# A change to a kernel

A Trainium2 kernel in Tile. Each change is traced through the code before it is run; then its result is given, and at the end why.

## The inputs

From the reference program:

~~~python
D_MODEL = 1024
BATCH = 1
SEQ = 256
DEPTH = 2
D_MIX = D_MODEL
HEAD_DIM = 64
RET_HEADS = 4
RET_WIDTH = RET_HEADS * HEAD_DIM
RET_CHUNK = 128
ROPE_BASE = 10000.0
NSA_HEADS = 8
NSA_KV_HEADS = 2
NSA_GROUP = NSA_HEADS // NSA_KV_HEADS
NSA_WIDTH = NSA_HEADS * HEAD_DIM
NSA_KV_WIDTH = NSA_KV_HEADS * HEAD_DIM
CMP_LEN = 32
CMP_STRIDE = 16
SEL_LEN = 64
N_SELECT = 16
WINDOW = 512
NSA_QBLOCK = 64
N_BRANCH = 3
FORCE_SCORE = 1.0e4
LRU_WIDTH = D_MIX - RET_WIDTH - NSA_WIDTH
LRU_BLOCKS = 4
LRU_BLOCK_DIM = LRU_WIDTH // LRU_BLOCKS
CONV_WIDTH = 4
LRU_C = 8.0
DEEPNORM_ALPHA = (2.0 * DEPTH) ** 0.25
DEEPNORM_BETA = (8.0 * DEPTH) ** -0.25
LN_EPS = 1e-5
IN_SIZES = (RET_WIDTH,) * 4 + (NSA_WIDTH,) + (NSA_KV_WIDTH,) * 6 + (NSA_WIDTH, NSA_HEADS * N_BRANCH, LRU_WIDTH, LRU_WIDTH)
D_IN = sum(IN_SIZES)
IN_SPLIT_POINTS = tuple(int(v) for v in np.cumsum(IN_SIZES)[:-1])
N_MIXERS = 2
DSW_GROUPS = ((128, 1), (512, 4), (2048, 16))
DSW_N_GROUPS = len(DSW_GROUPS)
def setup_inputs(seed=0):
    out = dict(first_inputs(seed))
    for name, value in second_inputs(seed + 1).items():
        if name != "x":
            out[name + "_2"] = value
    return out
def setup_inputs(seed=0):
    import zlib
    import numpy as np
    out = dict(_drawn_inputs(seed))
    spreads = {}
    factors = {'nsa_cmp_pos': 4.6,
     'lru_conv_b': 4.727,
     'lru_b_a': 8.0,
     'lru_b_x': 8.0,
     'norm_mix_2': 6.167,
     'norm_ffn_2': 3.516,
     'a_q_gain_2': 8.0,
     'a_k_gain_2': 8.0,
     'b_q_gain_2': 8.0,
     'b_k_gain_2': 8.0}
    for name, (base, spread) in spreads.items():
        noise = np.random.default_rng([zlib.crc32(name.encode()), seed]).standard_normal(out[name].shape)
        drawn = base * np.exp(spread * noise) if base else spread * noise
        out[name] = __import__('jax').numpy.asarray(drawn.astype(out[name].dtype))
    for name, factor in factors.items():
        out[name] = (out[name] * factor).astype(out[name].dtype)
    return out
~~~

## The kernel

This version passes the check below. Parts that the changes do not touch are left out, as marked.

~~~python
import math
from contextlib import ExitStack
import numpy as np
import concourse.bass as bass
import concourse.tile as tile
from concourse import mybir
F32 = mybir.dt.float32
F32R = mybir.dt.float32r
AF = mybir.ActivationFunctionType
OP = mybir.AluOpType
AX = mybir.AxisListType
S, D, DEPTH, DFF = 256, 1024, 2, 4096
ALPHA = (2.0 * DEPTH) ** 0.25
LN_EPS, RMS_EPS = 1e-5, 1e-6
NEG = -1e30
BIG = 3.0e38
NSA_C0 = 1024
REL_BUCKETS, REL_MAX = 32, 2048
def _pair(c0):
    return np.concatenate([np.r_[c0 + 64 * r:c0 + 64 * r + 64, c0 + 64 * (4 + r):c0 + 64 * (4 + r) + 64]
                           for r in range(4)])
def _chunks():
    r8 = list(range(8))
    halves = (r8[:4], r8[4:])
    ng, nq = _pair(2304), _pair(1024)
# ... lines 26 to 64 left out
CHUNKS = _chunks()
# ... lines 66 to 69 left out
W_TOTAL = _o
T_COS, T_SIN, T_NSIN = 0, 64, 128
T_VT, T_CM, T_DEC, T_MASK, T_BD = 192, 240, 272, 1296, 1552
T_N = 1560
P_POS, P_CW, P_CB, P_BA, P_BX, P_LAM, P_GAIN, P_G = 0, 128, 144, 148, 152, 156, 160, 164
P_N = 196
def _wrow(name, l, r):
    if name == "w_out" and 2 <= r < 6:
        return _pair(256)[(r - 2) * 128:(r - 1) * 128]
    return np.arange(r * 128, r * 128 + 128)
def _pack_weights(inp):
    w = np.empty(W_TOTAL, np.float32)
    for k, (a, l, rows, cols) in CHUNKS.items():
        off, nk, n = OFFS[k]
        m = 64 * nk * n
        for i in range(2):
            r = np.stack([_wrow(a, l, x) for x in rows[i * nk // 2:(i + 1) * nk // 2]], axis=1)
            w[off + i * m:off + i * m + m] = np.asarray(inp[a])[l][r.reshape(-1)][:, cols].reshape(-1)
    return w
# ... lines 89 to 116 left out
def _bucket(dist):
    n = np.maximum(dist, 0)
    nf = np.maximum(n, 1).astype(np.float32)
    half = REL_BUCKETS // 2
    large = half + (np.log(nf / np.float32(half)) / np.float32(math.log(REL_MAX / half))
                    * np.float32(REL_BUCKETS - half)).astype(np.int32)
    return np.where(n < half, n, np.minimum(large, REL_BUCKETS - 1))
def _onehot():
    m = np.arange(256)
    parts = [(2 * (127 - m) + 1, 1, 128), (2 * (127 - m), 1, 128), (2 * (127 - m) - 1, 1, 128),
             (2 * (127 - m), 4, 512), (2 * (127 - m), 16, 2048), (255 - np.arange(384), 1, 2048)]
    cols = []
    for d, dilation, window in parts:
        o = np.zeros((33, len(d)), np.float32)
        ok = (d >= 0) & (d <= window) & (d % dilation == 0)
        o[np.where(ok, _bucket(d), 32), np.arange(len(d))] = 1.0
        cols.append(o)
    return np.concatenate(cols, axis=1)
# ... lines 135 to 178 left out
    def __init__(self, halves, per, n):
        self.halves, self.per, self.n = halves, per, n
    def of(self, k, part):
        i, j = divmod(k, self.per)
        return self.halves[i][part][:, j * self.n:(j + 1) * self.n]
    def h(self, k):
        return self.of(k, 0)
    def l(self, k):
        return self.of(k, 1)
BANKS = {"acc": 2, "o": 1, "s": 3, "t": 2}
OUT_TAGS = ('acc', 'acc', 'o', 't')
EARLY = (0,)
HYB = [
    ("s A1.0 A1.1 turn.1 turn.0 ksw tab A3.0 A3.1 kvc cmp nq0 A2.0 lx A2.1 nq1 br.1 br.0 ret brt.1 brt.0 "
     "conv1 retn conv0 a2.1 rett a3.0 a1.1 ng0 lg a0.1 a3.1 lru ng1 O0.0 y1 a2.0 a1.0 y3 a0.0 y2 O1.0 O2.0 "
     "x O0.1 [ O3.0 S0 O2.1 O1.1 R0.0 O3.1 R0.1 ] S1 R1.0 R1.1"),
    ("A1.0 A3.0 A1.1 kvc nq1 nq0 A3.1 A2.0 turn.0 A2.1 turn.1 cmp ret retn ksw br.0 br.1 brt.0 a3.0 a0.0 "
     "brt.1 a2.0 rett a0.1 [ ng0 ] a1.0 a1.1 lx conv1 conv0 lg lru y2 a2.1 ng1 a3.1 O0.0 O2.0 y3 O3.0 y1 "
     "O1.0 O2.1 x S0 O1.1 O0.1 R0.0 O3.1 S1 R0.1 R1.0 R1.1")]
DSW = ("k0.0 b0 q0.0 b1 b3 q0.1 k0.1 q1.0 v0.0 v0.1 k1.0 k1.1 b2 q1.1 q3.0 q3.1 q2.0 v1.0 v1.1 q2.1 a0.1 "
    "k2.0 a0.0 a1.1 v2.0 k2.1 k3.0 k3.1 a1.0 v2.1 a2.0 v3.0 a2.1 v3.1 a3.0 a3.1 O0.0 [ O1.0 O1.1 R0.1 "
    "R0.0 O0.1 R1.0 R1.1 ]")
MOBA = ("b0 b1 q1.0 q0.0 q1.1 v1 a1.0.0 q0.1 v0 a1.0.1 a1.1.1 b2 q2.0 a0.1.1 a1.1.0 a0.0.0 a0.1.0 q2.1 a0.0.1 "
    "q3.0 v2 a2.0.1 a2.0.0 q3.1 b3 v3 a2.1.0 a3.1.0 a2.1.1 O0.0 a3.0.0 a3.0.1 O2.0 O1.0 O3.0 a3.1.1 R0.0 "
    "O2.1 O1.1 O3.1 O0.1 [ R0.1 R1.0 ] R1.1")
FFN = " ".join(["E r U1 U2"] + [f"D{c}.0 D{c}.1" + (f" U{c + 3}" if c < 13 else "") for c in range(14)]
               + ["D14.0 D15.0 [ D14.1 R0.0 D15.1 R0.1 ] R1.0 R1.1"])
FFN = [FFN, FFN]
TLSIM = True
APART = (False, True)
LN_ACT = (False, False)
W_BUFS = 8
R_BUFS = 3
WARM = 48
E2_BUFS = 5
Y_BUFS = 4
QT_BUFS = 4
V_BUFS = 3
PR_BUFS = 4
PT_BUFS = 3
PR2_BUFS = 5
PT2_BUFS = 5
LONG_BUFS = 4
def body(ctx, tc, a, out, stop=None):
    nc = tc.nc
    V, A, T, G = nc.vector, nc.scalar, nc.tensor, nc.gpsimd
    wts = a["wts"]
    cst = ctx.enter_context(tc.tile_pool(name="cst", bufs=1))
    wp = ctx.enter_context(tc.tile_pool(name="wp", bufs=3))
    ap_ = ctx.enter_context(tc.tile_pool(name="act", bufs=1))
    sp = ctx.enter_context(tc.tile_pool(name="small", bufs=3))
    ctx1 = ctx.enter_context(ExitStack())
    one = ctx1.enter_context(tc.tile_pool(name="block1", bufs=1))
    ps = ctx.enter_context(tc.tile_pool(name="ps", bufs=4, space=bass.MemoryType.PSUM))
    dr = ctx.enter_context(tc.tile_pool(name="dr", bufs=1, space=bass.MemoryType.DRAM))
    def e2(name="e2"):
        return ap_.tile([128, 512], F32, name=name, tag="e2", bufs=E2_BUFS)
    def bank(tag, name):
        return ps.tile([128, 512], F32, name=name, tag=tag, bufs=BANKS[tag])
    def small(n, name):
        return sp.tile([128, n], F32, name=name, tag=name)
    def load_half(key, i, pieces=1):
        off, nk, n = OFFS[key]
        m = nk // 2 * n
        h = wp.tile([128, 1024], F32R, name="wh", tag="wh", bufs=W_BUFS)
        l = wp.tile([128, 1024], F32R, name="wl", tag="wl", bufs=W_BUFS)
        rt = wp.tile([128, 1024], F32, name="wr", tag="wr", bufs=R_BUFS)
        w = m // pieces
        for c in range(0, m, w):
            raw = rt[:, c:c + w]
            nc.sync.dma_start(raw, bass.AP(tensor=wts.tensor, offset=wts.offset + off + i * 128 * m + c,
                                           ap=[[m, 128], [1, w]]))
            split(h[:, c:c + w], l[:, c:c + w], raw)
        return h, l
    def load(key):
        off, nk, n = OFFS[key]
        return Chunk([load_half(key, i) for i in range(2)], nk // 2, n)
    def mm3(o, sh, sl, mh, ml, start, stop):
        T.matmul(o, sh, mh, start=start, stop=False)
        T.matmul(o, sh, ml, start=False, stop=False)
        T.matmul(o, sl, mh, start=False, stop=stop)
    def new_xT():
        return (ap_.tile([128, 8, S], F32R, name="xh", tag="xh"), ap_.tile([128, 8, S], F32R, name="xl", tag="xl"))
    def split(h, l, src):
        A.activation(h, src, AF.Copy)
        V.tensor_tensor(l, src, h.bitcast(F32), op=OP.subtract)
    zero = cst.tile([128, 128], mybir.dt.bfloat16, name="zero")
# ... lines 266 to 277 left out
    ident = cst.tile([128, 128], F32, name="ident")
    tab = one.tile([128, T_N], F32, name="tab")
    par = cst.tile([128, P_N], F32, name="par")
# ... lines 281 to 283 left out
    xn = [cst.tile([128, D], F32, name=f"xn{t}") for t in range(2)]
    rel = cst.tile([33, 24], F32, name="rel")
    mask = tab[:, T_MASK:T_MASK + 256]
    nhalf = cst.tile([128, 16], F32, name="nhalf")
    G.memset(nhalf, -0.5)
    bias_d = dr.tile([8, 1280], F32, name="bias_d")
    bias_m = dr.tile([16, 384], F32, name="bias_m")
    sp4 = cst.tile([128, 4], F32, name="sp4")
    nsp4 = cst.tile([128, 4], F32, name="nsp4")
    hb = cst.tile([128, 8], F32, name="hb")
    gains = cst.tile([128, 2], F32, name="gains")
    def behind(dst, src):
        G.tensor_copy(dst[:1, :1], src[:1, :1])
    def tables(src):
        behind(tab[:, T_DEC:], src)
        nc.sync.dma_start(tab[:, T_DEC:], a["tab"][:, 128 + T_DEC:])
    def setup():
        lam = par[:, P_LAM:P_LAM + 4]
        V.tensor_scalar(hb, par[:, P_BA:P_BA + 8], 0.5, None, op0=OP.mult)
        nlam, e, z, z2, s_ = (small(4, n) for n in ("nlam", "lame", "lamz", "lamz2", "lams"))
        V.tensor_scalar(nlam, lam, -1.0, None, op0=OP.mult)
        V.tensor_tensor(e, lam, nlam, op=OP.min)
        A.activation(e, e, AF.Exp)
        V.tensor_scalar(z, e, 2.0, None, op0=OP.add)
        V.reciprocal(z, z)
        V.tensor_tensor(z, z, e, op=OP.mult)
        V.tensor_tensor(z2, z, z, op=OP.mult)
# ... lines 311 to 314 left out
        V.tensor_tensor(s_, s_, z, op=OP.mult)
        V.tensor_scalar(nlam, nlam, 0.0, 4.0, op0=OP.max, op1=OP.mult)
        V.scalar_tensor_tensor(sp4, s_, 8.0, nlam, op0=OP.mult, op1=OP.add)
# ... lines 318 to 322 left out
    def biases(_):
        nc.sync.dma_start(rel, a["rel"])
        for c, n, h, m, dst in ((0, 512, 0, 8, bias_d[:, :512]), (512, 256, 0, 8, bias_d[:, 512:768]),
# ... lines 326 to 333 left out
            nc.sync.dma_start(dst, b_sb[:m, :n])
    def bias_rows(dst, src, row):
        n, w = dst.shape[1:]
        step = src.shape[1] if w == 256 else 256
        src = src[row:row + 1, :]
        for b in range(4):
            nc.sync.dma_start(dst[32 * b:32 * b + 32],
                              bass.AP(tensor=src.tensor, offset=src.offset + 96 - 32 * b,
                                      ap=[[1, 32], [step, n], [1, w]]))
        V.stream_shuffle(dst, dst, [31 - i for i in range(32)])
    def a_proj(chunks, out_, t, parity=False):
        ks = [(c, k) for c in chunks for k in range(2 * c.per)]
        q = slice(t, S, 2) if parity else slice(t * 128, t * 128 + 128)
        for i, (c, k) in enumerate(ks):
            mm3(out_, xh[:, i, q], xl[:, i, q], c.h(k), c.l(k), i == 0, i == len(ks) - 1)
    def b_proj(c, j, o):
        for k in range(8):
            q = slice(j * 128, j * 128 + 128)
            T.matmul(o, c.h(k)[:, q], xh[:, k], start=k == 0, stop=False)
            T.matmul(o, c.h(k)[:, q], xl[:, k], start=False, stop=False)
            T.matmul(o, c.l(k)[:, q], xh[:, k], start=False, stop=k == 7)
    def b_pair(key, name):
        c = load(key)
        o = bank("acc", name)
        for j in range(2):
            b_proj(c, j, o[:, j * 256:(j + 1) * 256])
        return o
    def rpow(o, v, n):
        G.tensor_tensor(o, v, nhalf[:, :n], op=OP.pow)
    def new_y():
        return (ap_.tile([128, 2, S], F32R, name="yh", tag="yh", bufs=Y_BUFS),
                ap_.tile([128, 2, S], F32R, name="yl", tag="yl", bufs=Y_BUFS))
    def accumulators():
        x = [bank(t, "o") for t in OUT_TAGS]
        return [x[:2], x[2:]]
    def out_steps(keys, ys):
# ... lines 370 to 385 left out
        return os_, {f"O{i}.{t}": (lambda i=i, t=t: part(i, t)) for i in range(n) for t in range(2)}
    def run(steps, order):
        with ExitStack() as s:
            for x in order.split():
                if x == "[":
                    s.enter_context(tc.manual_schedule(engines={T.engine}))
                elif x == "]":
                    s.close()
                else:
                    steps.pop(x)()
        assert not steps, steps
    def softmax_unit(scores, width, adds, gate=None, apart=False):
        ng = len(adds)
        pr = pool.tile([128, 512], F32, name="pr", tag="pr", bufs=PR_BUFS if pool is one else PR2_BUFS)
        nm, dn = small(4, "anm"), small(4, "adn")
        groups = [slice(i * width, i * width + width) for i in range(ng)]
        c, i, s0, s, row = 0, 0, 0, None, None
        for q, *ops, n in scores:
            if s is None or (apart and q.base_partition() != row):
                s, s0, row = bank("s", "as"), c, q.base_partition()
            if len(ops) == 1:
                T.matmul(s[:, c - s0:c - s0 + n], q, ops[0], start=True, stop=True)
            else:
                mm3(s[:, c - s0:c - s0 + n], q, *ops, True, True)
            c += n
            while i < ng and groups[i].stop <= c:
                x, y, m = pr[:, groups[i]], s[:, groups[i].start - s0:groups[i].stop - s0], adds[i]
                if len(m.shape) == 3:
                    x, y = (z.rearrange("p (b c) -> p b c", b=2) for z in (x, y))
                V.tensor_tensor_reduce(x, y, m, -1.0, BIG, OP.add, OP.min, nm[:, i:i + 1])
                i += 1
        for i, g in enumerate(groups):
            A.activation(pr[:, g], pr[:, g], AF.Exp, scale=-1.0, bias=nm[:, i:i + 1], accum_out=dn[:, i:i + 1])
        V.reciprocal(dn[:, :ng], dn[:, :ng])
        if gate is not None:
            V.tensor_tensor(dn[:, :ng], dn[:, :ng], gate, op=OP.mult)
        for i, g in enumerate(groups):
            V.tensor_scalar(pr[:, g], pr[:, g], dn[:, i:i + 1], None, op0=OP.mult)
        pt = pool.tile([128, 512], F32, name="pt", tag="pt", bufs=PT_BUFS if pool is one else PT2_BUFS)
        tp = bank("t", "atp")
        for j in range(0, c, 128):
            T.transpose(tp[:, j:j + 128], pr[:, j:j + 128], ident)
        A.activation(pt[:, :c], tp[:, :c], AF.Copy)
        return pt
    pool = one
    def hybrid(l, nxt, before):
        nonlocal xh, xl
        ys = [new_y() for _ in range(4)]
        qkT = one.tile([128, 4, S], F32, name="qkT", tag="qkT", bufs=1)
        qh, ql = (one.tile([128, 4, S], F32R, name=n, tag=n, bufs=1) for n in ("qh", "ql"))
        kh, kl = (one.tile([128, 2, S], F32R, name=n, tag=n, bufs=1) for n in ("kh", "kl"))
        v = one.tile([128, 2, 256], F32, name="nv", tag="nv", bufs=1)
        rv = one.tile([128, 2, 256], F32, name="rv", tag="rv", bufs=1)
        rg, vcb, *att = (one.tile([128, 2, S], F32, name=n, tag="long", bufs=LONG_BUFS)
                         for n in ("rg", "vcb", "att", "att"))
        vcb = vcb.rearrange("p k s -> p (k s)")
        pcT = one.tile([128, S], F32, name="pcT", tag="pcT", bufs=1)
        kch, kcl = (one.tile([128, 32], F32R, name=n, tag=n, bufs=1) for n in ("kch", "kcl"))
        mem, w, gate = {}, {}, [None] * 2
        if l == 0:
            w["A1"] = first
        def proj(n, t, cols):
            if n not in w:
                w[n] = [load((n, l, i)) for i in (0, 1)]
            o = bank("acc", n + "o")
            a_proj(w[n], o[:, :cols], t)
            return o
# ... lines 453 to 464 left out
        def turned(t):
            t1 = mem.pop(("rot", t))
            tp = bank("t", "rtp")
            for j in range(4):
                T.transpose(tp[:, j * 128:(j + 1) * 128], t1[:, j * 128:(j + 1) * 128], ident)
            A.activation(qkT[:, :, t * 128:t * 128 + 128], tp.rearrange("p (j s) -> p j s", j=4), AF.Copy)
        def ret_values(t):
            o = proj("A2", t, 512)
            A.activation(rv[:, t], o[:, :256], AF.Copy)
            A.activation(rg[:, t], o[:, 256:], AF.Tanh, scale=0.5)
            V.scalar_tensor_tensor(rg[:, t], rg[:, t], 1.0, o[:, 256:], op0=OP.add, op1=OP.mult)
        def nsa_values(t):
            o = proj("A3", t, 280)
            A.activation(v[:, t], o[:, :256], AF.Copy)
            g = gate[t] = small(24, "gate")
            A.activation(g, o[:, 256:280], AF.Tanh, scale=0.5)
            V.scalar_tensor_tensor(g, g, 1.0, tab[:, T_VT + 24 * t:T_VT + 24 * t + 24], op0=OP.add, op1=OP.mult)
        def cmp_rows():
            cw = mem["cw"] = []
            for kv in range(2):
                cw.append(one.tile([128, 1024], F32, name="cw", tag="big", bufs=2))
# ... lines 486 to 489 left out
            for j in range(2):
                t2 = e2("t2")
                pos = par[:, P_POS + 64 * l + 32 * j:P_POS + 64 * l + 32 * j + 32].rearrange("p (b c) -> p b c", b=2)
                for g in range(2):
                    ks = o[g * 64:g * 64 + 64, j * 256:(j + 1) * 256]
                    for b in range(2):
                        src = bass.AP(tensor=ks.tensor, offset=ks.offset + b, ap=[ks.ap[0], [2, 16], [16, 15]])
                        V.tensor_tensor(t2[b * 64:b * 64 + 64, :480].rearrange("p (c g n) -> p c g n", g=2, n=15)[:, :, g],
                                        src, pos[g * 64:g * 64 + 64, b, :, None].to_broadcast([64, 16, 15]), op=OP.add)
                t2s.append(t2)
        def keys():
            o = b_pair(("B", l, "ksw"), "ksw")
            split(*(x.rearrange("p b s -> p (b s)") for x in (kh, kl)), o)
        def queries(i):
            o = b_pair(("B", l, f"nq{i}"), "nq")
            hi, lo = (x[:, 2 * i:2 * i + 2].rearrange("p j s -> p (j s)") for x in (qh, ql))
            A.activation(hi, o, AF.Copy, scale=0.125)
            V.scalar_tensor_tensor(lo, o, 0.125, hi.bitcast(F32), op0=OP.mult, op1=OP.subtract)
        def ret_sums():
# ... lines 509 to 536 left out
        def ret_turned():
            yn = mem.pop("yn")
            ytp = bank("t", "ytp")
            for t in range(2):
                for j in range(2):
                    T.transpose(ytp[:, j * 256 + t * 128:j * 256 + t * 128 + 128],
                                yn[:, t * 256 + j * 128:t * 256 + j * 128 + 128], ident)
            split(ys[0][0], ys[0][1], ytp.rearrange("p (k s) -> p k s", k=2))
        def compress():
# ... lines 546 to 548 left out
                for kv in range(2):
                    T.matmul(cps[kv * 64:kv * 64 + 64, :30], cw[kv][:, i * 64:i * 64 + 64],
                             t2s[kv][:, i * 30:(i + 1) * 30], start=i == 0, stop=i == 15)
            vcT = one.tile([64, 128], F32, name="vcT", tag="vcT", bufs=1)
            kcb = one.tile([128, 32], F32, name="kcb", tag="kcb", bufs=1)
            G.memset(kcb, 0.0)
            G.memset(vcT, 0.0)
            V.tensor_copy(kcb[:64, 0:15], cps[:64, 0:15])
            V.tensor_copy(kcb[64:, 16:31], cps[:64, 15:30])
# ... lines 558 to 564 left out
        def branch(t):
# ... lines 566 to 569 left out
            pc = mem["pc", t] = one.tile([128, 8, 16], F32, name="pc", tag="pc", bufs=2)
# ... lines 571 to 582 left out
        def branch_turned(t):
            pc = mem.pop(("pc", t))
            pcp = bank("t", "pcp")
            T.transpose(pcp[:, :128], pc.rearrange("p h n -> p (h n)"), ident)
            A.activation(pcT[:, t * 128:t * 128 + 128], pcp[:, :128], AF.Copy)
        def attention(r, t):
            n = 128 * (t + 1)
            q = slice(t * 128, t * 128 + 128)
            hs = range(2)
            sg = [tuple(x[64 * g:64 * g + 64, r, q] for x in (qh, ql))
                  + tuple(x[64 * g:64 * g + 64, :, :n] for x in (kh, kl)) + (2 * n,) for g in hs]
            m = mask[:, 256 - n:]
            if t == 0:
                gt = gate[0].rearrange("p (g r b) -> p g r b", g=2, r=4)[:, :, r, 1:]
                pt = softmax_unit(sg, n, [m] * 4, gt, APART[0])
                pts = [pt[:, :256], pt[:, 256:512]]
            else:
                pts = [softmax_unit(sg[g:g + 1], n, [m] * 2, gate[1][:, 3 * (4 * g + r) + 1:3 * (4 * g + r) + 3])
                       for g in hs]
            op = bank("o", "nop")
            T.matmul(op[:, :128], vcb[:, r * 128:(r + 1) * 128], pcT[:, q], start=True, stop=False)
            for b in range(2):
                for j in range(t + 1):
# ... lines 606 to 610 left out
        def lru_rows():
            bdw = mem["bdw"] = one.tile([128, 512], F32, name="bdw", tag="long", bufs=LONG_BUFS)
            nc.sync.dma_start(bdw, a["bd"][:, l * 512:l * 512 + 512])
            o = b_pair(("B", l, "lx"), "lx")
            lxp = mem["lxp"] = one.tile([128, 2, 260], F32, name="lxp", tag="lxp", bufs=1)
            G.memset(lxp[:, :, :4], 0.0)
            A.activation(lxp[:, :, 4:], o.rearrange("p (j s) -> p j s", j=2), AF.Copy)
            mem["xc"], mem["la"], mem["lt"], mem["li"] = (
                one.tile([128, 512], F32, name=n, tag="lru", bufs=4) for n in ("xc", "la", "lt", "li"))
# ... lines 620 to 638 left out
        def lru():
            xc, la, lt, li = (mem[n] for n in ("xc", "la", "lt", "li"))
            a2 = e2("a2")
            A.activation(a2, la, AF.Square)
            V.scalar_tensor_tensor(lt, a2, 1.0, lt, op0=OP.add, op1=OP.mult)
            A.activation(lt, lt, AF.Sqrt, scale=0.25)
            V.scalar_tensor_tensor(li, li, 1.0, xc, op0=OP.add, op1=OP.mult)
            V.tensor_tensor(li, li, lt, op=OP.mult)
            for j in range(2):
                q = slice(j * 256, j * 256 + 256)
                V.tensor_tensor_scan(lt[:, q], la[:, q], li[:, q], 0.0, op0=OP.mult, op1=OP.add)
        def silu2(n):
            o = b_pair(("B", l, n), n)
            th = mem[n] = one.tile([128, 512], F32, name=n + "t", tag="gt", bufs=3)
            A.activation(th, o, AF.Tanh, scale=0.5)
            V.scalar_tensor_tensor(th, th, 1.0, o, op0=OP.add, op1=OP.mult)
        def gated(n, i):
            th, (yh, yl) = mem.pop(n), (x.rearrange("p k s -> p (k s)") for x in ys[i])
            if i == 1:
                V.scalar_tensor_tensor(th, mem["lt"], 0.5, th, op0=OP.mult, op1=OP.mult)
            else:
                V.tensor_tensor(th, th, att[i - 2].rearrange("p k s -> p (k s)"), op=OP.mult)
            split(yh, yl, th)
        def stats(t):
            if not gb:
                for nme in ("lng", "lnb"):
                    gb.append(one.tile([128, 1024], F32, name="lngb", tag="big", bufs=2))
# ... lines 666 to 689 left out
            mem["norm", t] = nm, rs, sub
        def norm(t, hf):
            q = halves[hf]
            nm, rs, sub = mem["norm", t]
            V.scalar_tensor_tensor(xn[t][:, q], xn[t][:, q], nm, gb[0][:, q], op0=sub, op1=OP.mult)
            V.scalar_tensor_tensor(xn[t][:, q], xn[t][:, q], rs, gb[1][:, q], op0=OP.mult, op1=OP.add)
            transposed(xT, t, hf, nxt)
        halves = [slice(hf * 512, hf * 512 + 512) for hf in range(2)]
        gb, xT = [], []
        os_, steps = out_steps([("O", l, i) for i in range(4)], ys)
        for t in range(2):
# ... lines 701 to 706 left out
            for r in range(4):
                steps[f"a{r}.{t}"] = lambda r=r, t=t: attention(r, t)
        steps |= {"kvc": cmp_rows, "ksw": keys, "ret": ret_sums, "retn": ret_norm, "rett": ret_turned,
                  "cmp": compress, "lx": lru_rows, "lru": lru, "lg": lambda: silu2("lg"),
                  "y1": lambda: gated("lg", 1), "x": lambda: before(att[0][:, 0])}
        if l == 0:
            steps |= {"tab": lambda: tables(kh.bitcast(F32)[:, 0]), "s": setup}
        run(steps, HYB[l])
        xh, xl = xT
    def transposed(xT, t, hf, gi):
        tp = bank("s", "xtp")
        for j in range(4):
            c = hf * 512 + j * 128
            T.transpose(tp[:, j * 128:j * 128 + 128], xn[t][:, c:c + 128], ident)
        h, l = (x[:, 4 * hf:4 * hf + 4, t * 128:t * 128 + 128] for x in xT)
        tv = tp.rearrange("p (j s) -> p j s", j=4)
        if gi is None:
            return split(h, l, tv)
        g = [par[:, P_G + 8 * gi + 4 * hf + j:P_G + 8 * gi + 4 * hf + j + 1] for j in range(4)]
        for j in range(4):
            A.activation(h[:, j], tv[:, j], AF.Copy, scale=g[j])
        for j in range(4):
            V.scalar_tensor_tensor(l[:, j], tv[:, j], g[j], h[:, j].bitcast(F32), op0=OP.mult, op1=OP.subtract)
    def rms(name):
        out_ = []
        for t in range(2):
            sq, ss, r = e2("sq"), small(2, name + "s"), small(1, name)
            for hf in range(2):
                A.activation(sq, xn[t][:, hf * 512:hf * 512 + 512], AF.Square, accum_out=ss[:, hf:hf + 1])
            V.tensor_tensor(r, ss[:, 0:1], ss[:, 1:2], op=OP.add)
            V.tensor_scalar(r, r, 1.0 / D, RMS_EPS, op0=OP.mult, op1=OP.add)
            rpow(r, r, 1)
            out_.append(r)
        return out_
    def head_norm(src, n, r, r2, name):
        ms, sq, o = small(n, name + "ms"), e2("qsq"), e2("qn")
        by = "p (h d) -> p h d"
        A.activation(o[:, :n * 64], src, AF.Copy)
        src = o[:, :n * 64]
        A.activation(sq[:, :n * 64], src, AF.Square)
        V.tensor_reduce(ms, sq[:, :n * 64].rearrange(by, d=64), axis=AX.X, op=OP.add)
        V.tensor_scalar(ms, ms, r2, RMS_EPS, op0=OP.mult, op1=OP.add)
        rpow(ms, ms, n)
        V.tensor_scalar(ms, ms, r, None, op0=OP.mult)
        V.tensor_tensor(o[:, :n * 64].rearrange(by, d=64), src.rearrange(by, d=64),
                        ms[:, :, None].to_broadcast([128, n, 64]), op=OP.mult)
        return o
    def squares(r, name):
        out_ = []
        for t in range(2):
            r2 = small(1, name)
            V.tensor_scalar(r2, r[t], r[t], 1.0 / 64, op0=OP.mult, op1=OP.mult)
            out_.append(r2)
        return out_
    def values(pairs, yh, yl):
        op = bank("o", "aop")
        n = len(pairs[0])
        for i in range(n):
            for hd in range(2):
                T.matmul(op[64 * hd:64 * hd + 64, :128], pairs[hd][i][0], pairs[hd][i][1], start=i == 0, stop=i == n - 1)
        split(yh, yl, op[:, :128])
    def residual_steps(os_, scale, gi):
        xT = []
        def add(t, hf):
            if gi is not None and not xT:
                xT.extend(new_xT())
# ... lines 773 to 782 left out
    def dsw(r, gi):
        nonlocal xh, xl
        ro = []
        def deviations():
            if not ro:
                o = bank("t", "ro")
                for t in range(2):
                    for u in range(2):
                        T.matmul(o[64 * t:64 * t + 64, u:u + 1], ident[:, u::2], r[t], start=True, stop=True)
                rp = small(2, "rp")
                A.activation(rp, o[:, :2], AF.Copy)
                ro.extend([rp[:, 0:1], rp[:, 1:2]])
            return ro
        r2 = squares(r, "r2")
        ys = [new_y() for _ in range(2)]
        mem = {}
        def biased(s):
            mem["b", s] = bias = pool.tile([128, 10, 128], F32, name="bias", tag="bias", bufs=2)
            bias_rows(bias, bias_d, 2 * s)
        def proj(n, s, t):
            if t == 0:
                mem["w", n, s] = [load(("d" + n, s, j)) for j in (0, 1)]
                mem[n, s] = (pool.tile([128, 2, 384], F32, name="dv", tag="v", bufs=V_BUFS) if n == "v" else
                             pool.tile([128, 4, S], F32, name=f"d{n}T", tag="qT", bufs=QT_BUFS))
            o = bank("acc", "d" + n)[:, :384]
            a_proj(mem["w", n, s], o, t, n == "v")
            dst = mem[n, s]
            if n == "v":
                return A.activation(dst[:, t], o, AF.Copy, scale=deviations()[t])
            x = head_norm(o, 6, r[t], r2[t], "d")
            tp = bank("t", "dtp")
            for j in range(3):
                T.transpose(tp[:, j * 128:j * 128 + 128], x[:, j * 128:j * 128 + 128], ident)
            A.activation(dst.rearrange("p g (u s) -> p g u s", u=2)[:, :3, :, t * 64:t * 64 + 64],
                         tp[:, :384].rearrange("p (j i u) -> p j u i", j=3, u=2),
                         AF.Copy, scale=gains[:, 0:1] if n == "q" else 1.0)
        def attend(s, t):
            bias, qT, kT, v = (mem[x, s] for x in "bqkv")
            yh, yl = ys[s // 2]
            q = slice(t * 128, t * 128 + 128)
            pairs = []
            for hd in range(2):
                b = slice(64 * hd, 64 * hd + 64)
                x = bias[:, 5 * hd:5 * hd + 5].rearrange("p b c -> p (b c)")
                x = bass.AP(tensor=x.tensor, offset=x.offset + 128 * (1 - t), ap=[x.ap[0], [256 + 128 * t, 2], [1, 256]])
                pt = softmax_unit([(qT[b, 0, q], kT[b, 0], 256), (qT[b, 1, q], kT[b, 1, q], 128),
                                   (qT[b, 2, q], kT[b, 2, q], 128)], 512, [x])
                pairs.append([(v[:, u, 128 * g + 64 * hd:128 * g + 64 * hd + 64], pt[:, 128 * j:128 * j + 128])
                              for j, (u, g) in enumerate(((0, 0), (1, 0), (t, 1), (t, 2)))])
            values(pairs, yh[:, s % 2, t::2], yl[:, s % 2, t::2])
        os_, steps = out_steps([("do", j) for j in range(2)], ys)
        for s in range(4):
            steps[f"b{s}"] = lambda s=s: biased(s)
            for t in range(2):
                steps |= {f"{n}{s}.{t}": lambda n=n, s=s, t=t: proj(n, s, t) for n in "qkv"}
                steps[f"a{s}.{t}"] = lambda s=s, t=t: attend(s, t)
        xT, more = residual_steps(os_, None, gi)
        run(steps | more, DSW)
        if xT:
            xh, xl = xT
    def moba(r, gi):
# ... lines 844 to 846 left out
        mem = {}
        def biased(s):
            mem["b", s] = bias = pool.tile([128, 4, 256], F32, name="mbias", tag="bias", bufs=2)
            bias_rows(bias, bias_m, 4 * s)
        def proj(s, t):
            if t == 0:
                mem["w", s] = [load(("mqk", s, j)) for j in (0, 1)]
                mem["q", s] = pool.tile([128, 4, S], F32, name="mqT", tag="qT", bufs=QT_BUFS)
            o = bank("acc", "mqk")
            a_proj(mem["w", s], o, t)
            qT = mem["q", s]
            x = head_norm(o, 8, r[t], r2[t], "m")
            tp = bank("t", "mtp")
            for j in range(4):
                T.transpose(tp[:, j * 128:j * 128 + 128], x[:, j * 128:j * 128 + 128], ident)
            tv = tp.rearrange("p (j s) -> p j s", j=4)
            q = slice(t * 128, t * 128 + 128)
            A.activation(qT[:, 0:2, q], tv[:, 0:2], AF.Copy, scale=gains[:, 1:2])
            A.activation(qT[:, 2:4, q], tv[:, 2:4], AF.Copy)
        def mv(s):
            v = mem["v", s] = pool.tile([128, 2, 384], F32, name="mv", tag="v", bufs=V_BUFS)
            c = load(("mv", s))
            o = bank("acc", "mv")
            for t in range(2):
                a_proj([c], o[:, t * 256:t * 256 + 256], t)
                A.activation(v[:, t, :256], o[:, t * 256:t * 256 + 256], AF.Copy, scale=r[t])
        def attend(s, p, t):
            bias, qT, v = (mem[x, s] for x in "bqv")
            yh, yl = ys[s]
            n = 128 * (t + 1)
            q = slice(t * 128, t * 128 + 128)
            pt = softmax_unit([(qT[64 * hd:64 * hd + 64, p, q], qT[64 * hd:64 * hd + 64, 2 + p, :n], n)
                               for hd in range(2)], n, [bias[:, 2 * p + hd, 256 - n:] for hd in range(2)],
                              None, APART[1])
            pairs = [[(v[:, j, 128 * p + 64 * hd:128 * p + 64 * hd + 64],
                       pt[:, hd * n + j * 128:hd * n + j * 128 + 128]) for j in range(t + 1)]
                     for hd in range(2)]
            values(pairs, yh[:, p, q], yl[:, p, q])
        os_, steps = out_steps([("mo", j) for j in range(4)], ys)
# ... lines 886 to 895 left out
    def ffn(i, gi):
        nonlocal xh, xl
        os_ = accumulators()
        hid, w2 = {}, {}
        def up(c):
            w = load(("f1", i, c))
            yh, yl = hid[c] = new_y()
            o = bank("s", "f1")
            for j in range(2):
                b_proj(w, j, o[:, j * 256:j * 256 + 256])
            z = e2("fz")
            A.activation(z, o, AF.Relu)
            V.tensor_tensor(z, z, z, op=OP.mult)
            split(yh.rearrange("p k s -> p (k s)"), yl.rearrange("p k s -> p (k s)"), z)
        def up_early(cs):
            ws = [load(("f1", i, c)) for c in cs]
            for c in cs:
                hid[c] = new_y()
            for t in range(2):
                q = slice(t * 128, t * 128 + 128)
                for c, w in zip(cs, ws):
                    o = bank("s", "f1")
                    a_proj([w], o[:, :256], t)
                    z = e2("fz")
                    A.activation(z[:, :256], o[:, :256], AF.Relu)
                    V.tensor_tensor(z[:, :256], z[:, :256], z[:, :256], op=OP.mult)
                    tp = bank("t", "ftp")
                    for j in range(2):
                        T.transpose(tp[:, j * 128:j * 128 + 128], z[:, j * 128:j * 128 + 128], ident)
                    split(hid[c][0][:, :, q], hid[c][1][:, :, q], tp[:, :256].rearrange("p (j s) -> p j s", j=2))
        def down(c, t):
            yh, yl = hid[c]
            w = w2[c]
            q = slice(t * 128, t * 128 + 128)
            for hf in range(2):
                for k in range(2):
                    x = slice(hf * 512, hf * 512 + 512)
                    mm3(os_[t][hf], yh[:, k, q], yl[:, k, q], w.h(k)[:, x], w.l(k)[:, x],
                        c == 0 and k == 0, c == 15 and k == 1)
        def down_step(c, t):
            if c not in w2:
                w2[c] = load(("f2", i, c))
            down(c, t)
        def norms():
            for x in rms("r"):
                q = small(1, "fr2")
                V.tensor_tensor(q, x, x, op=OP.mult)
                r2.append(q)
        r2 = []
        xT, steps = residual_steps(os_, r2, gi)
        steps |= {"E": lambda: up_early(EARLY), "r": norms}
        steps |= {f"U{c}": lambda c=c: up(c) for c in range(16) if c not in EARLY}
        steps |= {f"D{c}.{t}": lambda c=c, t=t: down_step(c, t) for c in range(16) for t in range(2)}
        run(steps, FFN[i])
        if xT:
            xh, xl = xT
    def dump():
        for t in range(2):
            nc.sync.dma_start(out[t * 128:t * 128 + 128, :], xn[t])
    def load_x(src):
        for t in range(2):
            behind(xn[t], src)
            nc.sync.dma_start(xn[t], a["xn"][t])
# ... lines 959 to 962 left out
    if stop == 2:
        return dump()
    ctx1.close()
    pool = ctx.enter_context(tc.tile_pool(name="block2", bufs=1, reuse_waits="tile"))
    dsw(rms("r"), 1 if stop != 3 else None)
    if stop == 3:
        return
    ffn(0, 2 if stop != 4 else None)
    if stop == 4:
        return
    moba(rms("r"), 3 if stop != 5 else None)
    if stop == 5:
        return
    ffn(1, None)
def build(arrays, stop=None):
    import concourse.bacc as bacc
    nc = bacc.Bacc("TRN2", target_bir_lowering=False, num_devices=1)
    aps = {n: nc.dram_tensor("in_" + n, x.shape, mybir.dt.from_np(x.dtype), kind="ExternalInput").ap()
           for n, x in arrays.items()}
    out = nc.dram_tensor("out_0", (S, D), F32, kind="ExternalOutput").ap()
    with tile.TileContext(nc, schedule_with_timeline_sim=TLSIM) as tc:
        with ExitStack() as ctx:
            body(ctx, tc, aps, out, stop)
    return nc
def kernel(**inputs):
    from concourse.bass_utils import run_bass_kernel_spmd
    arrays = _pack(inputs)
    nc = build(arrays)
    r = run_bass_kernel_spmd(nc, [{"in_" + n: x for n, x in arrays.items()}], core_ids=[0])
    return r.results[0]["out_0"].reshape(1, S, D)
~~~

## The check

Each version is built for the chip and then run in the instruction-level simulator with its race detector on. The run must end, and the outputs must be finite and agree with the reference within bounds. A version can fail by a data race, a semaphore race, a deadlock, NaN or inf, wrong values, a read of memory that it has not written, or a refusal by the build. The simulator fills memory that was never written with NaN and refuses most reads of bytes that still belong to an earlier tile. Tile gives a tile its slot at its first write; tiles of one tag take their slots in the order in which the code first writes them, while other ready work may be reordered; a deadlock over slots is found when the kernel is built.

## Change 1, to the kernel above

~~~diff
--- before.py
+++ after.py
@@ -195,26 +195,24 @@
     ("A1.0 A3.0 A1.1 kvc nq1 nq0 A3.1 A2.0 turn.0 A2.1 turn.1 cmp ret retn ksw br.0 br.1 brt.0 a3.0 a0.0 "
      "brt.1 a2.0 rett a0.1 [ ng0 ] a1.0 a1.1 lx conv1 conv0 lg lru y2 a2.1 ng1 a3.1 O0.0 O2.0 y3 O3.0 y1 "
      "O1.0 O2.1 x S0 O1.1 O0.1 R0.0 O3.1 S1 R0.1 R1.0 R1.1")]
-DSW = ("k0.0 b0 q0.0 b1 b3 q0.1 k0.1 q1.0 v0.0 v0.1 k1.0 k1.1 b2 q1.1 q3.0 q3.1 q2.0 v1.0 v1.1 q2.1 a0.1 "
-    "k2.0 a0.0 a1.1 v2.0 k2.1 k3.0 k3.1 a1.0 v2.1 a2.0 v3.0 a2.1 v3.1 a3.0 a3.1 O0.0 [ O1.0 O1.1 R0.1 "
-    "R0.0 O0.1 R1.0 R1.1 ]")
-MOBA = ("b0 b1 q1.0 q0.0 q1.1 v1 a1.0.0 q0.1 v0 a1.0.1 a1.1.1 b2 q2.0 a0.1.1 a1.1.0 a0.0.0 a0.1.0 q2.1 a0.0.1 "
-    "q3.0 v2 a2.0.1 a2.0.0 q3.1 b3 v3 a2.1.0 a3.1.0 a2.1.1 O0.0 a3.0.0 a3.0.1 O2.0 O1.0 O3.0 a3.1.1 R0.0 "
-    "O2.1 O1.1 O3.1 O0.1 [ R0.1 R1.0 ] R1.1")
+DSW = ("b0 k0.0 q0.0 k0.1 q0.1 b1 k1.0 v0.0 k1.1 v0.1 q1.0 q1.1 a0.0 v1.0 a0.1 v1.1 k2.0 b2 k2.1 a1.0 q2.0 a1.1 "
+    "q2.1 v2.0 v2.1 k3.0 b3 k3.1 a2.0 q3.0 a2.1 q3.1 v3.0 v3.1 O0.0 a3.0 a3.1 [ O1.0 O0.1 R0.0 O1.1 R0.1 "
+    "R1.0 R1.1 ]")
+MOBA = ("b0 q0.0 b1 q0.1 v0 q1.0 a0.0.0 q1.1 a0.0.1 a0.1.1 v1 a0.1.0 b2 q2.0 a1.0.0 a1.1.1 q2.1 a1.0.1 v2 a1.1.0 "
+    "q3.0 b3 a2.0.0 a2.0.1 q3.1 a2.1.1 v3 a2.1.0 a3.0.0 O0.0 a3.1.0 O1.0 a3.0.1 O2.0 a3.1.1 O0.1 O3.0 O1.1 O2.1 [ R0.0 "
+    "O3.1 R0.1 R1.0 R1.1 ]")
 FFN = " ".join(["E r U1 U2"] + [f"D{c}.0 D{c}.1" + (f" U{c + 3}" if c < 13 else "") for c in range(14)]
                + ["D14.0 D15.0 [ D14.1 R0.0 D15.1 R0.1 ] R1.0 R1.1"])
 FFN = [FFN, FFN]
 TLSIM = True
-APART = (False, True)
 LN_ACT = (False, False)
 W_BUFS = 8
 R_BUFS = 3
 WARM = 48
 E2_BUFS = 5
 Y_BUFS = 4
-QT_BUFS = 4
 V_BUFS = 3
-PR_BUFS = 4
+PR_BUFS = 3
 PT_BUFS = 3
 PR2_BUFS = 5
 PT2_BUFS = 5
@@ -229,12 +227,19 @@
     sp = ctx.enter_context(tc.tile_pool(name="small", bufs=3))
     ctx1 = ctx.enter_context(ExitStack())
     one = ctx1.enter_context(tc.tile_pool(name="block1", bufs=1))
-    ps = ctx.enter_context(tc.tile_pool(name="ps", bufs=4, space=bass.MemoryType.PSUM))
+    ctxp = ctx.enter_context(ExitStack())
+    ps = ctxp.enter_context(tc.tile_pool(name="ps", bufs=4, space=bass.MemoryType.PSUM))
     dr = ctx.enter_context(tc.tile_pool(name="dr", bufs=1, space=bass.MemoryType.DRAM))
     def e2(name="e2"):
         return ap_.tile([128, 512], F32, name=name, tag="e2", bufs=E2_BUFS)
+    banks = BANKS
     def bank(tag, name):
-        return ps.tile([128, 512], F32, name=name, tag=tag, bufs=BANKS[tag])
+        return ps.tile([128, 512], F32, name=name, tag=tag, bufs=banks[tag])
+    def new_banks(use):
+        nonlocal ps, banks
+        ctxp.close()
+        ps = ctxp.enter_context(tc.tile_pool(name="ps", bufs=4, space=bass.MemoryType.PSUM, reuse_waits="tile"))
+        banks = use
     def small(n, name):
         return sp.tile([128, n], F32, name=name, tag=name)
     def load_half(key, i, pieces=1):
@@ -394,26 +399,17 @@
                 else:
                     steps.pop(x)()
         assert not steps, steps
-    def softmax_unit(scores, width, adds, gate=None, apart=False):
-        ng = len(adds)
+    def softmax_unit(scores, width, gate=None):
+        ng = len(scores)
         pr = pool.tile([128, 512], F32, name="pr", tag="pr", bufs=PR_BUFS if pool is one else PR2_BUFS)
         nm, dn = small(4, "anm"), small(4, "adn")
         groups = [slice(i * width, i * width + width) for i in range(ng)]
-        c, i, s0, s, row = 0, 0, 0, None, None
-        for q, *ops, n in scores:
-            if s is None or (apart and q.base_partition() != row):
-                s, s0, row = bank("s", "as"), c, q.base_partition()
-            if len(ops) == 1:
-                T.matmul(s[:, c - s0:c - s0 + n], q, ops[0], start=True, stop=True)
-            else:
-                mm3(s[:, c - s0:c - s0 + n], q, *ops, True, True)
-            c += n
-            while i < ng and groups[i].stop <= c:
-                x, y, m = pr[:, groups[i]], s[:, groups[i].start - s0:groups[i].stop - s0], adds[i]
-                if len(m.shape) == 3:
-                    x, y = (z.rearrange("p (b c) -> p b c", b=2) for z in (x, y))
-                V.tensor_tensor_reduce(x, y, m, -1.0, BIG, OP.add, OP.min, nm[:, i:i + 1])
-                i += 1
+        c = ng * width
+        for i, (y, m) in enumerate(scores):
+            x = pr[:, groups[i]]
+            if len(m.shape) == 3:
+                x = x.rearrange("p (b c) -> p b c", b=2)
+            V.tensor_tensor_reduce(x, y, m, -1.0, BIG, OP.add, OP.min, nm[:, i:i + 1])
         for i, g in enumerate(groups):
             A.activation(pr[:, g], pr[:, g], AF.Exp, scale=-1.0, bias=nm[:, i:i + 1], accum_out=dn[:, i:i + 1])
         V.reciprocal(dn[:, :ng], dn[:, :ng])
@@ -427,13 +423,27 @@
             T.transpose(tp[:, j:j + 128], pr[:, j:j + 128], ident)
         A.activation(pt[:, :c], tp[:, :c], AF.Copy)
         return pt
+    def halves_split(h, l, src, axis):
+        for hd in range(2):
+            b = slice(64 * hd, 64 * hd + 64)
+            x = (b,) + (slice(None),) * axis + (hd,)
+            A.activation(h[x], src[b], AF.Copy)
+        for hd in range(2):
+            b = slice(64 * hd, 64 * hd + 64)
+            x = (b,) + (slice(None),) * axis + (hd,)
+            V.tensor_tensor(l[x], src[b], h[x].bitcast(F32), op=OP.subtract)
+    def zeroed(x, axis):
+        for hd in range(2):
+            G.memset(x[(slice(64 - 64 * hd, 128 - 64 * hd),) + (slice(None),) * axis + (hd,)].bitcast(F32), 0.0)
     pool = one
+    kz = [one.tile([128, 2, 2, S], F32R, name=n, tag=n, bufs=1) for n in ("kh", "kl")]
+    for x in kz:
+        zeroed(x, 0)
     def hybrid(l, nxt, before):
         nonlocal xh, xl
         ys = [new_y() for _ in range(4)]
         qkT = one.tile([128, 4, S], F32, name="qkT", tag="qkT", bufs=1)
         qh, ql = (one.tile([128, 4, S], F32R, name=n, tag=n, bufs=1) for n in ("qh", "ql"))
-        kh, kl = (one.tile([128, 2, S], F32R, name=n, tag=n, bufs=1) for n in ("kh", "kl"))
         v = one.tile([128, 2, 256], F32, name="nv", tag="nv", bufs=1)
         rv = one.tile([128, 2, 256], F32, name="rv", tag="rv", bufs=1)
         rg, vcb, *att = (one.tile([128, 2, S], F32, name=n, tag="long", bufs=LONG_BUFS)
@@ -499,7 +509,7 @@
                 t2s.append(t2)
         def keys():
             o = b_pair(("B", l, "ksw"), "ksw")
-            split(*(x.rearrange("p b s -> p (b s)") for x in (kh, kl)), o)
+            halves_split(*kz, o.rearrange("p (b s) -> p b s", b=2), 0)
         def queries(i):
             o = b_pair(("B", l, f"nq{i}"), "nq")
             hi, lo = (x[:, 2 * i:2 * i + 2].rearrange("p j s -> p (j s)") for x in (qh, ql))
@@ -549,7 +559,7 @@
                 for kv in range(2):
                     T.matmul(cps[kv * 64:kv * 64 + 64, :30], cw[kv][:, i * 64:i * 64 + 64],
                              t2s[kv][:, i * 30:(i + 1) * 30], start=i == 0, stop=i == 15)
-            vcT = one.tile([64, 128], F32, name="vcT", tag="vcT", bufs=1)
+            vcT = e2("vcT")[:64, :128]
             kcb = one.tile([128, 32], F32, name="kcb", tag="kcb", bufs=1)
             G.memset(kcb, 0.0)
             G.memset(vcT, 0.0)
@@ -589,16 +599,22 @@
             n = 128 * (t + 1)
             q = slice(t * 128, t * 128 + 128)
             hs = range(2)
-            sg = [tuple(x[64 * g:64 * g + 64, r, q] for x in (qh, ql))
-                  + tuple(x[64 * g:64 * g + 64, :, :n] for x in (kh, kl)) + (2 * n,) for g in hs]
             m = mask[:, 256 - n:]
             if t == 0:
                 gt = gate[0].rearrange("p (g r b) -> p g r b", g=2, r=4)[:, :, r, 1:]
-                pt = softmax_unit(sg, n, [m] * 4, gt, APART[0])
+                s = bank("s", "as")
+                mm3(s.rearrange("p (g b n) -> p g b n", g=2, b=2), qh[:, r, q], ql[:, r, q],
+                    *(x[:, :, :, :128] for x in kz), True, True)
+                pt = softmax_unit([(s[:, n * i:n * i + n], m) for i in range(4)], n, gt)
                 pts = [pt[:, :256], pt[:, 256:512]]
             else:
-                pts = [softmax_unit(sg[g:g + 1], n, [m] * 2, gate[1][:, 3 * (4 * g + r) + 1:3 * (4 * g + r) + 3])
-                       for g in hs]
+                pts = []
+                for g in hs:
+                    s = bank("s", "as")
+                    mm3(s.rearrange("p (b n) -> p b n", b=2), qh[:, r, q], ql[:, r, q], *(x[:, g] for x in kz),
+                        True, True)
+                    pts.append(softmax_unit([(s[:, n * i:n * i + n], m) for i in range(2)], n,
+                                            gate[1][:, 3 * (4 * g + r) + 1:3 * (4 * g + r) + 3]))
             op = bank("o", "nop")
             T.matmul(op[:, :128], vcb[:, r * 128:(r + 1) * 128], pcT[:, q], start=True, stop=False)
             for b in range(2):
@@ -710,11 +726,12 @@
                   "cmp": compress, "lx": lru_rows, "lru": lru, "lg": lambda: silu2("lg"),
                   "y1": lambda: gated("lg", 1), "x": lambda: before(att[0][:, 0])}
         if l == 0:
-            steps |= {"tab": lambda: tables(kh.bitcast(F32)[:, 0]), "s": setup}
+            steps |= {"tab": lambda: tables(kz[0].bitcast(F32)[:64, 0, 0]), "s": setup}
         run(steps, HYB[l])
         xh, xl = xT
     def transposed(xT, t, hf, gi):
-        tp = bank("s", "xtp")
+        tp = (bank("s", "xtp") if banks["s"] > 1 or hf == 0 else
+              ps.tile([128, 2, 512], F32, name="xtp", tag="as", bufs=1)[:, 0])
         for j in range(4):
             c = hf * 512 + j * 128
             T.transpose(tp[:, j * 128:j * 128 + 128], xn[t][:, c:c + 128], ident)
@@ -738,6 +755,16 @@
             rpow(r, r, 1)
             out_.append(r)
         return out_
+    def new_q():
+        return [pool.tile([128, 3, S], F32R, name=n, tag=n, bufs=2) for n in ("aqh", "aql")]
+    def new_keys(shape):
+        x = [pool.tile(shape, F32R, name=n, tag=n, bufs=2) for n in ("akh", "akl")]
+        for y in x:
+            zeroed(y, len(shape) - 3)
+        return x
+    def scaled_split(h, l, src, g):
+        A.activation(h, src, AF.Copy, scale=g)
+        V.scalar_tensor_tensor(l, src, g, h.bitcast(F32), op0=OP.mult, op1=OP.subtract)
     def head_norm(src, n, r, r2, name):
         ms, sq, o = small(n, name + "ms"), e2("qsq"), e2("qn")
         by = "p (h d) -> p h d"
@@ -803,7 +830,7 @@
             if t == 0:
                 mem["w", n, s] = [load(("d" + n, s, j)) for j in (0, 1)]
                 mem[n, s] = (pool.tile([128, 2, 384], F32, name="dv", tag="v", bufs=V_BUFS) if n == "v" else
-                             pool.tile([128, 4, S], F32, name=f"d{n}T", tag="qT", bufs=QT_BUFS))
+                             new_q() if n == "q" else new_keys([128, 3, 2, 2, 128]))
             o = bank("acc", "d" + n)[:, :384]
             a_proj(mem["w", n, s], o, t, n == "v")
             dst = mem[n, s]
@@ -813,20 +840,27 @@
             tp = bank("t", "dtp")
             for j in range(3):
                 T.transpose(tp[:, j * 128:j * 128 + 128], x[:, j * 128:j * 128 + 128], ident)
-            A.activation(dst.rearrange("p g (u s) -> p g u s", u=2)[:, :3, :, t * 64:t * 64 + 64],
-                         tp[:, :384].rearrange("p (j i u) -> p j u i", j=3, u=2),
-                         AF.Copy, scale=gains[:, 0:1] if n == "q" else 1.0)
+            c = slice(t * 64, t * 64 + 64)
+            if n == "q":
+                for u in range(2):
+                    scaled_split(*(x.rearrange("p g (u s) -> p g u s", u=2)[:, :3, u, c] for x in dst),
+                                 tp[:, :384].rearrange("p (j i u) -> p j u i", j=3, u=2)[:, :, u], gains[:, 0:1])
+            else:
+                halves_split(*(x[:, :, :, :, c] for x in dst), tp[:, :384].rearrange("p (j i u) -> p j u i", j=3, u=2), 2)
         def attend(s, t):
-            bias, qT, kT, v = (mem[x, s] for x in "bqkv")
+            bias, (qh, ql), (kh, kl), v = (mem[x, s] for x in "bqkv")
             yh, yl = ys[s // 2]
             q = slice(t * 128, t * 128 + 128)
             pairs = []
+            sc = ps.tile([128, 2, 2, 2, 128], F32, name="as", tag="as", bufs=1)
+            mm3(sc[:, 0], qh[:, 0, q], ql[:, 0, q], *(x[:, 0].rearrange("p u h c -> p h u c") for x in (kh, kl)),
+                True, True)
+            for g in (1, 2):
+                mm3(sc[:, 1, :, g - 1], qh[:, g, q], ql[:, g, q], kh[:, g, t], kl[:, g, t], True, True)
             for hd in range(2):
-                b = slice(64 * hd, 64 * hd + 64)
                 x = bias[:, 5 * hd:5 * hd + 5].rearrange("p b c -> p (b c)")
                 x = bass.AP(tensor=x.tensor, offset=x.offset + 128 * (1 - t), ap=[x.ap[0], [256 + 128 * t, 2], [1, 256]])
-                pt = softmax_unit([(qT[b, 0, q], kT[b, 0], 256), (qT[b, 1, q], kT[b, 1, q], 128),
-                                   (qT[b, 2, q], kT[b, 2, q], 128)], 512, [x])
+                pt = softmax_unit([(sc[:, :, hd].rearrange("p b u c -> p b (u c)"), x)], 512)
                 pairs.append([(v[:, u, 128 * g + 64 * hd:128 * g + 64 * hd + 64], pt[:, 128 * j:128 * j + 128])
                               for j, (u, g) in enumerate(((0, 0), (1, 0), (t, 1), (t, 2)))])
             values(pairs, yh[:, s % 2, t::2], yl[:, s % 2, t::2])
@@ -851,18 +885,18 @@
         def proj(s, t):
             if t == 0:
                 mem["w", s] = [load(("mqk", s, j)) for j in (0, 1)]
-                mem["q", s] = pool.tile([128, 4, S], F32, name="mqT", tag="qT", bufs=QT_BUFS)
+                mem["q", s] = new_q()
+                mem["k", s] = new_keys([128, 2, 2, S])
             o = bank("acc", "mqk")
             a_proj(mem["w", s], o, t)
-            qT = mem["q", s]
             x = head_norm(o, 8, r[t], r2[t], "m")
             tp = bank("t", "mtp")
             for j in range(4):
                 T.transpose(tp[:, j * 128:j * 128 + 128], x[:, j * 128:j * 128 + 128], ident)
             tv = tp.rearrange("p (j s) -> p j s", j=4)
             q = slice(t * 128, t * 128 + 128)
-            A.activation(qT[:, 0:2, q], tv[:, 0:2], AF.Copy, scale=gains[:, 1:2])
-            A.activation(qT[:, 2:4, q], tv[:, 2:4], AF.Copy)
+            scaled_split(*(x[:, :2, q] for x in mem["q", s]), tv[:, 0:2], gains[:, 1:2])
+            halves_split(*(x[:, :, :, q] for x in mem["k", s]), tv[:, 2:4], 1)
         def mv(s):
             v = mem["v", s] = pool.tile([128, 2, 384], F32, name="mv", tag="v", bufs=V_BUFS)
             c = load(("mv", s))
@@ -871,13 +905,14 @@
                 a_proj([c], o[:, t * 256:t * 256 + 256], t)
                 A.activation(v[:, t, :256], o[:, t * 256:t * 256 + 256], AF.Copy, scale=r[t])
         def attend(s, p, t):
-            bias, qT, v = (mem[x, s] for x in "bqv")
+            bias, (qh, ql), k, v = (mem[x, s] for x in "bqkv")
             yh, yl = ys[s]
             n = 128 * (t + 1)
             q = slice(t * 128, t * 128 + 128)
-            pt = softmax_unit([(qT[64 * hd:64 * hd + 64, p, q], qT[64 * hd:64 * hd + 64, 2 + p, :n], n)
-                               for hd in range(2)], n, [bias[:, 2 * p + hd, 256 - n:] for hd in range(2)],
-                              None, APART[1])
+            sc = bank("s", "as")
+            mm3(sc[:, :2 * n].rearrange("p (h n) -> p h n", h=2), qh[:, p, q], ql[:, p, q],
+                *(x[:, p, :, :n] for x in k), True, True)
+            pt = softmax_unit([(sc[:, n * hd:n * hd + n], bias[:, 2 * p + hd, 256 - n:]) for hd in range(2)], n)
             pairs = [[(v[:, j, 128 * p + 64 * hd:128 * p + 64 * hd + 64],
                        pt[:, hd * n + j * 128:hd * n + j * 128 + 128]) for j in range(t + 1)]
                      for hd in range(2)]
@@ -964,9 +999,11 @@
         return dump()
     ctx1.close()
     pool = ctx.enter_context(tc.tile_pool(name="block2", bufs=1, reuse_waits="tile"))
+    new_banks(BANKS | {"s": 1})
     dsw(rms("r"), 1 if stop != 3 else None)
     if stop == 3:
         return
+    new_banks(BANKS)
     ffn(0, 2 if stop != 4 else None)
     if stop == 4:
         return
~~~

### Trace

1. The hunks, in order.
- `DSW`, `MOBA`: new step orders. `APART`, `QT_BUFS` removed. `PR_BUFS` 4 to 3.
- `ps` moves into `ctxp`; `new_banks` closes and reopens the PSUM pool.
- `softmax_unit` loses its matmuls and takes (score, mask) pairs.
- New `halves_split`, `zeroed`; `kz` is two `[128,2,2,256]` F32R tiles in `one`, tags kh, kl.
- `keys` fills `kz`; `vcT` moves to tag e2; hybrid `attention` uses 128-row `mm3`; `tab` reads `kz[0]`.
- `transposed` takes tag "as", `[128,2,512]`, when `banks["s"] == 1` and hf = 1.
- `new_q` (aqh, aql), `new_keys` (akh, akl), bufs 2; `scaled_split`.
- dsw `proj`/`attend`: split operands, score tile `sc` of two banks.
- moba `proj`/`attend`: likewise, tag s.
- Driver: `new_banks` before `dsw` and before `ffn(0)`.

2. Pool nesting. `ctxp` is now entered before `dr`, and `ps` after `one`. `ctx1.close()` already released `one` while later pools were open. `new_banks` releases a PSUM pool, the only one in that memory, then opens its successor with `reuse_waits="tile"`. No PSUM tile crosses a swap: `os_` is made inside each phase, and `r`, `xh`, `xl` are SBUF.

3. PSUM count. In dsw: acc 2 + o 1 + s 1 + t 2 + as 2 (2·2·2·128·4 = 4096 bytes) = 8 banks. Both "as" tiles are 4096 bytes with bufs 1. Elsewhere 2+1+3+2 = 8. It fits.

4. Are all bytes of `kz` written? `zeroed(x,0)`: hd 0 clears partitions 64:128 of index 0, hd 1 clears 0:64 of index 1. `halves_split` writes partitions 0:64 of index 0 and 64:128 of index 1. Together that is the whole tile. Layer 1 rewrites only the data halves. `tab` follows `ksw` and reads `[:64,0,0]`, written data. `h[x]` and `src[b]` share a start partition, and `src` is PSUM, so `tensor_tensor` has one SBUF input.

5. Hybrid scores. t = 0: output (g, b, 128) = 512 columns; group i = 2g+b matches `gt` ordered (g, b). Query rows of the other group meet zeros. t = 1: `x[:, g]` is (b, 256), 512 columns, one bank. Values equal the old 64-row products, and these score matmuls are now all full-row, so two row tiles no longer write one score bank here. `pr` is dead after its transposes within one call, so 3 slots suffice.

6. `vcT` on e2, 5 slots. Layer 0 order before `cmp`: rotary steps, `turn.1 turn.0`, two `t2` in `kvc`. Layer 1 likewise has both `turn` steps before `cmp`. At most two `t2` plus `vcT` are live in printed lines; its readers and the rotary tiles are left out.

7. dsw keys. Shape (g, u, h, 128), `zeroed` axis 5−3 = 2 selects h. `halves_split` gets `[128,3,2,2,64]`, index (b, :, :, hd) gives `[64,3,2,64]`; source (j, u, i) with i = 384/6 = 64 agrees. t = 0 fills columns 0:64, t = 1 fills 64:128. Three free dims, the same count as the removed activation. Queries: two `scaled_split` calls per t, `[128,3,64]` each, cover u·128 + t·64.

8. dsw scores. `sc[:,0]` is bank 0, (h, u, c), moving operand permuted to match. `sc[:,1,:,g-1]` writes columns h·256 + (g−1)·128 of bank 1. g = 2 starts with `start=True`, which by the Trainium skill's page "PSUM — Partial Sum Buffer" clears the bank's bits, not data; the g = 1 group has already finished and is not continued. `sc[:,:,hd]` reads (b, u c): b = 0 is g0 over 256 keys, b = 1 is g1 then g2, the old column order, so `pairs` and the bias pattern hold.

9. dsw slots. akh: k0.0, k1.0, then k2.0 needs slot of s = 0, whose readers a0.0, a0.1 come earlier; k3.0 follows a1.1. aqh: q2.0 after a0.1, q3.0 after a1.1. bias: b2 after a0.1, b3 after a1.1. v (3): v3.0 after a0.1. Weights, 8 slots, 4 halves per projection: k0, q0 take 8; k1 follows k0.1; v0 follows q0.1; each later load follows the t = 1 step two loads back.

10. dsw tail with the accumulators. `O0.0` comes before `a3.0 a3.1`, which need tags t (`atp`) and o (`aop`). `os_[0]` is acc, acc; `os_[1]` is o, t, first written at `O0.1`, after a3.1. No printed step after `O0.0` asks for acc. R0.0 follows O1.0; R1.x follow O1.1. `transposed` uses s for hf 0 and "as" for hf 1, free after a3.1. The tail "[ O1.0 O0.1 R0.0 O1.1 R0.1 R1.0 R1.1 ]" under the manual PE order has every producer first. `part` and `add` are left out.

11. moba slots. q2.0 follows a0.1.0, the last s = 0 reader; q3.0 and b3 follow a1.1.0; b2 follows a0.1.0; v3 follows all a0. Data: a0.0.0 (t = 0) reads keys `:128` and q 0:128 from q0.0; a1.1.1 (s 1, p 1, t 1) follows q1.1 and v1; a2.0.1 follows q2.1; a3.0.1 follows q3.1. Weights: q0 4, v0 2, q1 4 waits for q0's slots, released at q0.1, earlier.

12. moba tail. O0.0 follows v3, the last acc user. O2.0 follows all a2. a3.1.1 precedes O0.1, which takes o and t. O3.0 follows a3.0.0 and a3.1.0. Is R0.0 early? O0.0–O3.0 all precede it; O3.1 precedes R1.0. The four O weight chunks, 2 halves each if loaded by `load`, make 8 live at O3.0, equal to `W_BUFS`. Keys `[128,2,2,256]`, axis 1: index (b, :, hd) gives `[64,2,128]`, matching `tv[:,2:4]`. Score at t = 1 is 2·256 = 512 columns.

13. SBUF per partition. block1: kh, kl grow 2 to 4 KiB each (+4096), pr −2048, vcT −512: net +1536 bytes. block2: qT 16 KiB removed; aqh, aql 4×3 KiB = 12; akh, akl 4×6 KiB = 24; net +20 KiB. block2 total: bias 10, v 9, pr 10, pt 10, plus 36 = 75 KiB. Outside: wp 76, act 10+16+16 = 42, xn 8, constants about 2, small a few: about 130, total about 205 KiB. The Trainium skill's page "SBUF — State Buffer" gives about 208 usable. In bytes: 76800 + 77824 + 43008 + 8192 = 205824; ident 512, par 784, zero 256, rest about 300 gives 207700, leaving about 5100 of about 212,800 for `small`: roughly 25 tags × 3 slots, about 2400 bytes if every slot were 32 bytes, and more because some are wider (`gate` is 96). Some tiles are left out, so the margin is narrow but positive. block1 printed tags sum to about 71–75 KiB, similar.

14. Legality of F32R operands. The memset writes through an F32 bitcast into tiles later read as F32R by matmul; zero is exact, and the Trainium skill does not say whether the build checks such a producer. The moving operands now have up to three free dims and one output is strided in PSUM; each output stays within one bank, as required.

15. Weighing. No fault is certain on the printed lines. Remaining risks: a build refusal over SBUF space or the F32R memset, or a slot deadlock in omitted lines. The riskiest new access is the 128-row matmul over `kh`/`kl`, closed by `zeroed(y, len(shape) - 3)` with `halves_split` covering the complement. The version is expected to pass.

Verdict before the run: it passes the check (chance of passing: 62 in 100).

### Result

The version passed the check.

## Why change 1 passed

A near version deadlocked:

~~~text
DeadlockException: Deadlock detected!
Tile dv_5025 (needed by I-5026, InstMatmult from kernel.py::262) is waiting for a slot of tag 'acc' of pool 'ps' (bufs=2); all of that tag's slots are held by o_4986, o_4987.
Tile wh_5394 (needed by I-5398, InstActivation from kernel.py::268) is waiting for a slot of tag 'wh' (without tag= or offset=, a tile's tag is its name) of pool 'wp' (bufs=8); all of that tag's slots are held by wh_5000, wh_5006, wh_5012, wh_5018, wh_5191, wh_5197, wh_5294, wh_5300.
[cut]
~~~

From that version to this one:

~~~diff
--- before.py
+++ after.py
@@ -197,8 +197,8 @@
      "O1.0 O2.1 x S0 O1.1 O0.1 R0.0 O3.1 S1 R0.1 R1.0 R1.1")]
 DSW = ("b0 k0.0 q0.0 k0.1 q0.1 b1 k1.0 v0.0 k1.1 v0.1 q1.0 q1.1 a0.0 v1.0 a0.1 v1.1 k2.0 b2 k2.1 a1.0 q2.0 a1.1 "
-    "q2.1 v2.0 v2.1 k3.0 b3 k3.1 a2.0 q3.0 a2.1 q3.1 O0.0 v3.0 v3.1 O0.1 a3.0 a3.1 [ O1.0 O1.1 R0.1 "
-    "R0.0 R1.0 R1.1 ]")
+    "q2.1 v2.0 v2.1 k3.0 b3 k3.1 a2.0 q3.0 a2.1 q3.1 v3.0 v3.1 O0.0 a3.0 a3.1 [ O1.0 O0.1 R0.0 O1.1 R0.1 "
+    "R1.0 R1.1 ]")
 MOBA = ("b0 q0.0 b1 q0.1 v0 q1.0 a0.0.0 q1.1 a0.0.1 a0.1.1 v1 a0.1.0 b2 q2.0 a1.0.0 a1.1.1 q2.1 a1.0.1 v2 a1.1.0 "
-    "q3.0 O0.0 b3 a2.0.0 a2.0.1 q3.1 a2.1.1 v3 a2.1.0 O1.0 O0.1 a3.0.1 a3.1.1 a3.0.0 O1.1 a3.1.0 O2.0 O2.1 [ O3.0 R0.0 "
+    "q3.0 b3 a2.0.0 a2.0.1 q3.1 a2.1.1 v3 a2.1.0 a3.0.0 O0.0 a3.1.0 O1.0 a3.0.1 O2.0 a3.1.1 O0.1 O3.0 O1.1 O2.1 [ R0.0 "
     "O3.1 R0.1 R1.0 R1.1 ]")
 FFN = " ".join(["E r U1 U2"] + [f"D{c}.0 D{c}.1" + (f" U{c + 3}" if c < 13 else "") for c in range(14)]
~~~

The tightest place is the PSUM tag `acc` in the rewritten `DSW` and `MOBA` orders. The rule comes from the code and the message: `BANKS` gives `acc` 2 slots, `OUT_TAGS = ('acc', 'acc', 'o', 't')` puts both t = 0 accumulators on it, and a tile takes its slot at its first write. `O0.0` therefore takes both slots.

The near version ran `q3.1 O0.0 v3.0 v3.1`. Step `v3.0` calls `bank("acc", "d" + n)`, named `dv`, and the message shows `dv_5025` waiting on `acc`, held by `o_4986, o_4987`. Those accumulators likely free only after `O1.0` and the `R0` steps (`part` and `add` are left out). `O1.0` needs the output of `a3.0` and `a3.1`, which read the values of `v3.0`, so the cycle closes. The wait of `wh_5394` is likely a consequence. Tile found this while building, so no program existed.

This version runs `v3.0 v3.1 O0.0`, and no later step asks for `acc`. It also places `O0.1`, which takes `o` and `t`, after `a3.1`, whose `aop` and `atp` need those tags. In `MOBA`, `O0.0` follows `q3.1` and `v3`, and `O0.1` follows `a3.1.1`. The near version broke these orders too; the cut message does not show them (not run separately).

The trace in hindsight. Step 10 decided it: "No printed step after `O0.0` asks for acc"; step 12 made the same check for moba.

Step 12, "make 8 live at O3.0", is false on its own assumption: `O0.1` precedes `O3.0` and ends chunk 0, leaving 6 halves. Step 13, "block1 printed tags sum to about 71–75 KiB", is false: they sum to 78336 bytes, 76.5 KiB, 1536 above block2.

Steps 6, 10 and 12 rested on left-out lines, and the `small` total in step 13 was a guess. The result settles SBUF space, the pool swap and the memset into F32R tiles for the build and simulator, not for the chip.

To carry over. When a step order is rewritten and long-lived accumulators share PSUM tags with short-lived tiles, find the step that first writes each accumulator. If it fills the tag, check that no later step on which its release depends asks for that tag.
